# A change to a kernel

A Trainium2 kernel in raw Bass. Each change is traced through the code before it is run; then its result is given, and at the end why.

## The inputs

From the reference program:

~~~python
D_MODEL = 1024
BATCH = 1
SEQ = 256
DEPTH = 2
GRID_W = 64
N_BRANCH = 4
BRANCH_W = 256
HEAD_DIM = 64
ATT_HEADS = 4
ATT_KV_HEADS = 2
ATT_BLOCK = 128
ROPE_THETA = 10000.0
QK_EPS = 1e-6
RW_HEADS = 4
RW_DECAY_LORA = 64
RW_A_LORA = 64
RW_G_LORA = 128
RW_GN_EPS = 64e-5
RW_SIZES = (BRANCH_W, BRANCH_W, BRANCH_W, RW_DECAY_LORA, RW_DECAY_LORA, RW_A_LORA, RW_G_LORA)
RW_COLS = sum(RW_SIZES)
S5_GROUP = 16
S5_GROUPS = BRANCH_W // S5_GROUP
S5_STATE = 64
ML_HEADS = 4
ML_CHUNK = 64
ML_CONV_W = 5
IN_SIZES = (ATT_HEADS * HEAD_DIM, ATT_KV_HEADS * HEAD_DIM, ATT_KV_HEADS * HEAD_DIM, RW_COLS, BRANCH_W,
            2 * BRANCH_W, BRANCH_W, 2 * ML_HEADS, 2 * ML_HEADS, BRANCH_W)
IN_COLS = sum(IN_SIZES)
D_FF = 2816
N_EXPERTS = 8
TOP_K = 2
D_FF_EXPERT = 3584
N_DENSE = (DEPTH + 1) // 2
N_MOE = DEPTH // 2
ALPHA = (2 * DEPTH) ** 0.25
BETA = (8 * DEPTH) ** -0.25
LN_EPS = 1e-5
kernel_name = 'hybrid_gated_parallel_encoder'
~~~

The reference program's inputs, by name, type and shape:

~~~text
x: float32 [1, 256, 1024]
w_in: float32 [2, 1024, 2896]
b_in: float32 [2, 2896]
att_gq: float32 [2, 64]
att_gk: float32 [2, 64]
rw_mix: float32 [2, 2, 1088]
rw_w0: float32 [2, 2, 256]
rw_w2: float32 [2, 2, 64, 256]
rw_a0: float32 [2, 256]
rw_a2: float32 [2, 64, 256]
rw_g2: float32 [2, 128, 256]
rw_kk: float32 [2, 256]
rw_ka: float32 [2, 256]
rw_rk: float32 [2, 4, 64]
rw_ln_g: float32 [2, 256]
rw_ln_b: float32 [2, 256]
s5_lam_re: float32 [2, 2, 16, 64]
s5_lam_im: float32 [2, 2, 16, 64]
s5_log_dt: float32 [2, 2, 16]
s5_b_re: float32 [2, 16, 64, 16]
s5_b_im: float32 [2, 16, 64, 16]
s5_c_re: float32 [2, 2, 16, 16, 64]
s5_c_im: float32 [2, 2, 16, 16, 64]
s5_d: float32 [2, 256]
s5_glu_w: float32 [2, 256, 256]
s5_glu_b: float32 [2, 256]
ml_conv_w: float32 [2, 5, 512]
ml_conv_b: float32 [2, 512]
ml_ib: float32 [2, 2, 4]
ml_fb: float32 [2, 2, 4]
w_gate: float32 [2, 4, 1024, 1024]
b_gate: float32 [2, 4, 1024]
w_branch: float32 [2, 4, 256, 1024]
w_out: float32 [2, 1024, 1024]
ln1_g: float32 [2, 1024]
ln1_b: float32 [2, 1024]
ffn_w1: float32 [1, 1024, 2816]
ffn_w3: float32 [1, 1024, 2816]
ffn_w2: float32 [1, 2816, 1024]
moe_router: float32 [1, 1024, 8]
moe_w1: float32 [1, 8, 1024, 3584]
moe_w3: float32 [1, 8, 1024, 3584]
moe_w2: float32 [1, 8, 3584, 1024]
ln2_g: float32 [2, 1024]
ln2_b: float32 [2, 1024]
~~~

## The kernel

This version passes the check below. Parts that the changes do not touch are left out, as marked.

~~~python
from contextlib import ExitStack
import numpy as np
import concourse.bass as bass
from concourse import mybir
from concourse.alu_op_type import AluOpType as ALU
F32 = mybir.dt.float32
I32 = mybir.dt.int32
U32 = mybir.dt.uint32
ACT = mybir.ActivationFunctionType
AX = mybir.AxisListType.X
P = 128
T = 256
TT = T // P
# ... lines 14 to 22 left out
NE = 8
# ... lines 24 to 26 left out
CAP = 88
RING = 4
EX_RING = 7
# ... lines 30 to 57 left out
for _name, _n in [("ident", P), ("mean64", P), ("sum64", P), ("rot", P), ("cos", T), ("sin", T), ("cmask", 4 * CH),
                  ("lmask", 12 * CH), ("reset", T), ("trow", T), ("win", 2 * 3 * P), ("before", P), ("ones", P),
                  ("cap", CAP), ("eye64", CH), ("e8", NE), ("eps", 8), ("resid", 2 * P)]:
    CO[_name] = (sum(n for _, n in CO.values()), _n)
NCO = sum(n for _, n in CO.values())
def constants():
# ... lines 64 to 103 left out
    put("cap", np.broadcast_to(np.arange(CAP), (P, CAP)))
# ... lines 105 to 114 left out
def encoder(nc, A):
    with ExitStack() as ctx:
        def sb(name, shape, dt=F32):
            return ctx.enter_context(nc.sbuf_tensor(name, shape, dt))
        def sem(name):
            return ctx.enter_context(nc.semaphore(name))
        banks = [ctx.enter_context(nc.psum_tensor(f"bank{i}", [P, 512], F32)) for i in range(8)]
# ... lines 122 to 138 left out
        arena = sb("arena", [P, ARENA])
# ... lines 140 to 158 left out
        S = {n: sem(n) for n in (
# ... lines 160 to 171 left out
            "ro_logits", "ro_done", "ro_diff", "ro_exp", "sel_ready", "xg_filled", "xg_ready", "sc_filled",
            "wT_ready", "passes_ready", "rank_moved",
            "ys_ready", "yT_turned", "ys_lo", "ys_hi",
            "z_filled", "z_init", "z_added", "selw_turned", "y_part", "xs_staged", "xg_gathered",
            "xg_moved", "part_filled")}
        slot_loaded = [sem(f"slot{i}_loaded") for i in range(RING)]
        extra_loaded = [sem(f"extra{i}_loaded") for i in range(EX_RING - RING)]
# ... lines 179 to 284 left out
        extra = [area(UNIT * k, UNIT) for k in range(EX_RING - RING)]
# ... lines 286 to 288 left out
        xg, xg_next = area(12836, KT, CAP), area(13604, KT, CAP)
        ys_part, x_cols = area(14372, 2 * P), area(14628, TT, 2 * P)
        ys = area(12836, D)
        sel, selw, selwT = area(15396, TT, CAP), area(18640, TT, P), area(15780, T)
        ro = area(16036, 40, 16)
        logitsT = area(16800, T)
        CAPP = 96
        yT = area(17100, 2, KT, CAPP)
# ... lines 297 to 315 left out
        BLOCKS = EX_STEPS // EX_RING
        HIDDEN_BANK, HIDDEN_LAST = (0, 1, 0, 1, 0, 1, 4), (3, 3, 2, 2, 2, 2, 7)
        ACTIVE_H = ff_h.rearrange("p a b -> p (a b)")[:, 0:EX_RING * CAP].rearrange("p (a b) -> p a b", a=EX_RING)
        ex_slot, ex_loaded = [], []
        for m in range(EX_RING):
# ... lines 321 to 328 left out
        def _(pe):
            releases = {}
            def open_bank(name, release, count=None, bank=None):
# ... lines 332 to 339 left out
                return banks[job_at[name]]
# ... lines 341 to 450 left out
            def rwkv(L):
# ... lines 452 to 486 left out
                for dp in range(4):
                    for cp in range(2):
                        b = open_bank(("rwM", L, dp, cp), "rw_M")
                        for c in range(2):
                            ch = 2 * cp + c
# ... lines 492 to 498 left out
                for lev in range(6):
                    if lev in TOKENS_LEVEL:
                        k = TOKENS_LEVEL.index(lev)
                        for dp in range(4):
                            b = open_bank(("rwt", L, k, dp), "rw_tok")
                            for cp in range(2):
                                last = nc.tensor.transpose(b[:, cp * P:(cp + 1) * P],
                                                           (rw_BT, rw_KT)[k][:, dp, cp * P:(cp + 1) * P], ident)
# ... lines 507 to 601 left out
            def s5_read(L, n):
# ... lines 603 to 607 left out
                for k in range(4):
                    for i in range(4):
                        col = (0, 1, 2, 2)[k]
                        last = mm(banks[6 + half][32 * i:32 * i + 32, 0:T],
# ... lines 612 to 744 left out
            def dense():
# ... lines 746 to 749 left out
                def hidden(s, i, first=True):
# ... lines 751 to 753 left out
                    h_products(ring[:, i, :], banks[i % 2], None if i or not first else 1)
                def down(s, i, last_step=False):
                    pe.wait_ge(S["h_ready"], s + 1)
                    for k in range(4):
                        last = mm(banks[2 + k][:, :], ff_h[:, i, (k // 2) * P:(k // 2 + 1) * P],
                                  ring[:, i, 2 * D + (k % 2) * 512:2 * D + (k % 2 + 1) * 512],
                                  start=False, stop=last_step, skip_group_check=True)
                        if last_step and k == 1:
                            last.then_inc(S["dn_half"], 1)
                    last.then_inc(S["unit_used"], 1)
                hidden(0, 0)
                hidden(1, 1)
                all_banks_free()
                for k in range(4):
                    residual(banks[2 + k], k // 2, k % 2, False)
                down(0, 0)
                with pe.Fori(0, FF_STEPS - 2, 4) as s:
                    for i in range(4):
                        hidden(s + i + 2, (i + 2) % 4, first=False)
                        down(s + i + 1, (i + 1) % 4)
                down(FF_STEPS - 1, (FF_STEPS - 1) % 4, True)
                issued["unit_used"] += FF_STEPS
            def router():
                assert len(jobs) % RB == 0
                b = open_bank(("route",), "ro_logits")
                for kt in range(KT):
                    if kt % 2 == 0:
                        wait_xT(pe, 3, kt // 2)
                    last = mm(b[0:NE, 0:T], M("router", kt * NE, NE), xT[:, kt, :], start=(kt == 0), stop=(kt == KT - 1))
                fill(last)
                pe.wait_ge(S["ro_logits"], 1)
                b = open_bank(("logits",), "dve_freed")
                for tt in range(TT):
                    last = nc.tensor.transpose(b[:, tt * NE:(tt + 1) * NE], logitsT[0:NE, tt * P:(tt + 1) * P],
                                               ident[0:NE, 0:NE])
                fill(last)
                all_banks_free()
                for k in range(4):
                    residual(banks[4 + k], k // 2, k % 2, False).then_inc(S["z_filled"], 1)
                pe.wait_ge(S["ro_done"], 1)
                b = open_bank(("rank",), "dve_freed")
                mm(b[:, 0:NE], C("before"), ro[:, 0, 0:NE], start=True, stop=True)
                mm(b[:, NE:2 * NE], C("ones"), ro[:, 0, 0:NE], start=True, stop=False)
                mm(b[:, NE:2 * NE], C("before"), ro[:, 0, NE:2 * NE], start=False, stop=True)
                mm(b[:, 2 * NE:3 * NE], C("ones"), ro[:, 0, 0:NE], start=True, stop=False)
                fill(mm(b[:, 2 * NE:3 * NE], C("ones"), ro[:, 0, NE:2 * NE], start=False, stop=True))
            def experts():
                h0 = FF_STEPS
                used_before["experts"] = issued["unit_used"]
                pe.wait_ge(S["sel_ready"], 1)
                for g in range(2):
                    for k in range(4):
                        kt = 4 * g + k
                        last = gather(banks[g], k * CAP, lambda tt, c: x_tok[:, tt, kt * P + c:kt * P + c + STRIP])
                    last.then_inc(S["xg_filled"], 1)
                pe.wait_ge(S["passes_ready"], 1)
                passes = pe.value_load(n_pass[0:1, 0:1], min_val=1, max_val=3)
                pe.wait_ge(S["z_init"], 4)
                def turn_y(bank, at, src, dts):
                    for n, dt in enumerate(dts):
                        last = nc.tensor.transpose(bank[0:CAP, at + n * P:at + (n + 1) * P], src[:, dt, 0:CAP], ident)
                    return last
                def turn(bank, at, src):
                    for c in range(0, P, STRIP):
                        last = mm(bank[c:c + STRIP, at:at + P], src[:, c:c + STRIP], ident, start=True, stop=True)
                    return last
                def block(it, at):
                    loads = pe.snap(at * 16)
                    steps = pe.snap(at * EX_RING)
                    def hidden(s):
                        sem_, before = ex_loaded[s]
                        pe.wait_ge(sem_, loads + 16 * (before + 1))
                        pe.wait_ge(S["h_ready"], steps + (h0 + s - HIDDEN_LAST[s] + 1))
                        strips(ex_slot[s], xg, banks[HIDDEN_BANK[s]])
                    def down(s):
                        pe.wait_ge(S["h_ready"], steps + (h0 + s + 1))
                        for dt in range(KT):
                            for c in range(0, P, STRIP):
                                o = 2 * D + dt * P + c
                                last = mm(banks[2 + dt // 4][c:c + STRIP, dt % 4 * CAP:(dt % 4 + 1) * CAP],
                                          ex_slot[s][:, o:o + STRIP], ACTIVE_H[:, s, :],
                                          start=(s == 0 and dt % 4 == 0), stop=(s == EX_RING - 1),
                                          skip_group_check=True)
                        last.then_inc(S["unit_used"], 1)
                    pe.wait_ge(S["xg_moved"], it + 1)
                    hidden(0)
                    hidden(1)
# ... lines 841 to 847 stand in the diff
                        down(s)
                    pe.wait_ge(S["sel_ready"], it + 2)
                    pe.wait_ge(S["xs_staged"], at + 1)
                    for i in range(2):
                        last = gather(banks[7], i * CAP, lambda tt, c: x_cols[:, tt, i * P + c:i * P + c + STRIP])
# ... lines 853 to 858 stand in the diff
                                      selwT[0:CAP, tt * P + c:tt * P + c + STRIP], ys_part[0:CAP, :], start=True,
# ... lines 860 to 877 stand in the diff
                pe.wait_ge(S["y_part"], passes * (NE * BLOCKS) + 1)
                turn_y(banks[0], 0, yT[:, 1, :, :], range(0, 4)).then_inc(S["yT_turned"], 1)
                turn_y(banks[1], 0, yT[:, 1, :, :], range(4, 8)).then_inc(S["yT_turned"], 1)
                for k in range(4):
                    total(k)
                pe.wait_ge(S["wT_ready"], passes * NE + 1)
                for tt in range(TT):
                    for hf in range(2):
                        pe.wait_ge(S[("ys_lo", "ys_hi")[hf]], 1)
                        last = mm(banks[FINAL_BANK[2 * tt + hf]][:, :], selwT[0:CAP, tt * P:(tt + 1) * P],
                                  ys[0:CAP, hf * 512:(hf + 1) * 512], start=False, stop=True, skip_group_check=True)
                    last.then_inc(S["sc_filled"], 1)
            def gather(bank, at, cols):
                for tt in range(TT):
                    for c in range(0, P, STRIP):
                        last = mm(bank[c:c + STRIP, at:at + CAP], cols(tt, c), sel[:, tt, :], start=(tt == 0),
                                  stop=(tt == 1), skip_group_check=True)
                return last
            def strips(w, rhs, bank):
                for g in range(2):
                    for kt in range(KT):
                        for c in range(0, P, STRIP):
                            at = (g * KT + kt) * P + c
                            last = mm(bank[c:c + STRIP, g * CAP:(g + 1) * CAP], w[:, at:at + STRIP], rhs[:, kt, :],
                                      start=(kt == 0), stop=(kt == KT - 1), skip_group_check=True)
                last.then_inc(S["h_filled"], 1)
            pe.wait_ge(S["ident_loaded"], 16)
            transposed_x(0, lambda tt, hf: pe.wait_ge(S["x_loaded"], 32))
            for L in range(DEPTH):
                project(L)
                if L == 0:
                    pe.wait_ge(S["cst_loaded"], 16)
                s5_end(L)
                attention(L)
                rwkv(L)
                mlstm(L)
                branch(L, 3, range(4))
                out_projection(L)
                transposed_x(2 * L + 1, lambda tt, hf: pe.wait_ge(S["ln_z"], 4 * L + 2 * tt + hf + 1))
                if L == 0:
                    dense()
                    assert len(jobs) % RB == 0
                    transposed_x(2, lambda tt, hf: pe.wait_ge(S["ln_z2"], 2 * tt + hf + 1))
                else:
                    router()
                    experts()
        def bank_of(eng, key):
            eng.wait_ge(S["bank_filled"], filled_at[key])
            return banks[job_at[key]]
        def two(b):
            return b[:, :].rearrange("p (a b) -> p a b", a=2)
        def flat(a):
            return a.rearrange("p a b -> p (a b)")
        @block.scalar
        def _(act):
            step = stepper(act, "act_step")
            f = nc.scalar.activation
            def read_xT(call):
                if call == 0:
                    for g in (0, 2):
                        b = bank_of(act, ("xT", call, g))
                        step(nc.scalar.copy(xT[:, 2 * g:2 * g + 2, :], two(b)), "xT_ready", hold=False)
                    return
                for tt, hf in ((0, 0), (0, 1), (1, 0)):
                    b = bank_of(act, ("xT", call, tt, hf))
                    for k in range(4):
                        kt = 4 * hf + k
                        ins = f(xT[:, kt, tt * P:(tt + 1) * P], b[:, k * P:(k + 1) * P], ACT.Identity,
                                scale=ln_cols[:, call - 1, 0, kt:kt + 1], bias=ln_cols[:, call - 1, 1, kt:kt + 1])
                        if k == 3 or (tt and k == 1):
                            step(ins, "xT_ready", hold=False)
            def gate(L, br, k):
                b = bank_of(act, ("gate", L, br, k))
                act.wait_ge(S["rw_params"], L + 1)
                if br == 3 and k < 2:
                    act.wait_ge(S["mg_sum"], sums_done(L, 0, k))
                for q in range(2):
                    ins = f(gate_chunk(br, k)[:, q * T:(q + 1) * T], two(b)[:, q, :], ACT.Tanh, scale=0.5,
                            bias=small[:, 64 + 8 * br + 2 * k + q:65 + 8 * br + 2 * k + q])
                step(ins, "mg_gate", hold=False)
# ... lines 958 to 1140 left out
            def dense():
                for s in range(2):
                    gate_hidden(s, s, T, banks[s], first=True)
                for s in range(2, FF_STEPS):
                    gate_hidden(s, s, T, banks[s % 2])
# ... lines 1146 to 1150 left out
            def experts():
                act.wait_ge(S["z_filled"], 4)
                for k in range(4):
                    nc.scalar.copy(z_sum[:, k // 2, (k % 2) * 512:(k % 2 + 1) * 512], banks[4 + k][:, :])\
                        .then_inc(S["z_init"], 1)
                act.wait_ge(S["passes_ready"], 1)
                passes = act.value_load(n_pass[0:1, 0:1], min_val=1, max_val=3)
                h0 = FF_STEPS
                with act.Fori(0, passes) as ps:
                    for e in range(NE):
                        it = act.snap(ps * NE + e)
                        steps = act.snap(it * EX_STEPS)
                        at = act.snap(it * BLOCKS)
                        for s in range(EX_STEPS):
                            b = s // EX_RING
                            if s % EX_RING == 0:
# ... lines 1167 to 1170 left out
                            u = s - 2 + EX_RING
                            if u % 2 and (u >= EX_RING or e) and (u < EX_STEPS or e < NE - 1):
                                act.wait_ge(S["unit_used"], steps + (used_before["experts"] + s - 1))
                                act.dma_start(ex_slot[u % EX_RING], A["moe"][e + u // EX_STEPS, u % EX_STEPS])\
                                    .then_inc(ex_loaded[u % EX_RING][0], 16)
                            gate_hidden(h0 + s, s, CAP, banks[HIDDEN_BANK[s % EX_RING]], before=steps)
                    act.wait_ge(S["xg_gathered"], ps * (NE * BLOCKS) + NE * BLOCKS)
                act.wait_ge(S["yT_turned"], 1)
                nc.scalar.copy(ys[0:CAP, 0:512], banks[0][0:CAP, :]).then_inc(S["ys_lo"], 1)
# ... lines 1180 to 1209 left out
        def _(dve):
            step = stepper(dve, "dve_step")
            tt_, ts, stt, cp = (nc.vector.tensor_tensor, nc.vector.tensor_scalar, nc.vector.scalar_tensor_tensor,
# ... lines 1213 to 1239 left out
            def attention_out(L):
                for n in range(4):
                    h = 64 * (n % 2)
                    b = bank_of(dve, ("att", L, n))
                    step(cp(brT[h:h + 64, 0, n // 2, :], b[h:h + 64, 0:T]), "at_done")
# ... lines 1245 to 1301 left out
            def beside(L, lev):
# ... lines 1303 to 1318 left out
                if lev == ROWS_LEVEL:
                    dve.wait_ge(S["ml_ln"], L + 1)
                    step(stt(r[2], r[1], 0.0, r[2], ALU.min, ALU.subtract))
                    back = slice(None, None, -1)
# ... lines 1323 to 1332 left out
                if lev == 4:
                    b = bank_of(dve, ("mlT", L))
                    for k in range(4):
                        d = k % 2
                        dst = ml_col[:, :, 8 * (k // 2) + 2 * d:8 * (k // 2) + 2 * d + 2].rearrange("p h t -> p t h")
                        ins = cp(dst, b[:, k * 16:(k + 1) * 16].rearrange("p (t r) -> p t r", t=2)[:, :, 4 * d:4 * d + 4])
                    step(ins, "ml_col")
            def rwkv(L):
# ... lines 1341 to 1382 left out
                step(cp(rw_tot, chunked(rw_cin)[:, :, :, CH - 1]))
# ... lines 1384 to 1389 left out
                step(cp(flat(rw_cex[:, 2:4, :]), flat(rw_cin[:, 2:4, :])))
                step(cp(flat(rw_cin[:, 2:4, :]), flat(rw_kt_tmp())), "rw_cum")
                dve.wait_ge(S["rw_exp"], L + 1)
                for d in range(2):
                    r = slice(2 * d, 2 * d + 2)
# ... lines 1395 to 1399 left out
                for d in range(2):
                    r = slice(2 * d, 2 * d + 2)
# ... lines 1402 to 1411 left out
                for lev in range(6):
# ... lines 1413 to 1417 left out
                    for d in range(2):
                        if lev == 0:
                            eye, r = bc(C("eye64"), 1, 8), slice(8 * d, 8 * d + 8)
# ... lines 1421 to 1432 left out
                for s in range(NCH):
# ... lines 1434 to 1443 left out
                    for d in range(2):
                        y = rw_Y[:, :, ch[d] * CH:(ch[d] + 1) * CH]
                        src = b[:, d * P:(d + 1) * P].rearrange("p (q t) -> p q t", q=2)
                        ins = cp(y, src) if s < 2 else tt_(y, src, y, ALU.add)
# ... lines 1448 to 1480 left out
            def s5(L):
                q = lambda k: s5_q[:, k, :]
                for n in range(4):
# ... lines 1484 to 1494 left out
                    back = slice(None, None, -1) if d else slice(None)
# ... lines 1496 to 1517 left out
                for k in range(2):
                    ins = stt(s5_y[:, k, :], proj[:, U0 + k, 2:2 + T], V("s5d", k), banks[6 + k][:, 0:T], ALU.mult,
# ... lines 1520 to 1581 left out
            def read_xT(call):
                if call == 0:
                    for g in (1, 3):
                        b = bank_of(dve, ("xT", call, g))
                        step(cp(xT[:, 2 * g:2 * g + 2, :], two(b)), "xT_ready_dve", hold=False)
# ... lines 1587 to 1603 left out
            def dense_sums(tt, hf):
                if tt:
                    dve.wait_ge(S["unit_used"], used_before["dense"] + FF_STEPS)
                return banks[2 + 2 * tt + hf][:, :]
            def final_sums(tt, hf):
                dve.wait_ge(S["sc_filled"], tt + 1)
                return banks[FINAL_BANK[2 * tt + hf]][:, :]
            def norm(k, sums, scale, name=None):
                for tt in range(TT):
# ... lines 1613 to 1615 left out
                    if k == 3:
                        dve.wait_ge(S["lnp_loaded"], 16)
                        for hf in range(2):
                            o = slice(hf * 512, (hf + 1) * 512)
# ... lines 1620 to 1623 left out
                    for hf in range(2):
                        o = slice(hf * 512, (hf + 1) * 512)
# ... lines 1626 to 1629 left out
                            step(ts(x_tok[:, tt, o], sums(tt, hf), ln_mv[:, tt, 0:1], ln_rstd[:, tt:tt + 1], ALU.subtract,
                                    ALU.mult), name, hold=False)
            def gate_hidden(s, i, n, bank, before=None):
                dve.wait_ge(S["h_silu"], s + 1)
                if before is not None:
                    dve.wait_ge(S["unit_used"], s - 3 + before)
                tt_(ff_h[:, i, 0:n], ff_sl[:, i % 2, 0:n], bank[:, n:2 * n], ALU.mult).then_inc(S["h_ready"], 1)
            def dense():
                for s in range(4):
                    gate_hidden(s, s, T, banks[s % 2])
                for s in range(4, FF_STEPS):
                    gate_hidden(s, s % 4, T, banks[s % 2], used_before["dense"])
                    if s == S5_TABLES_AT[0]:
                        dve.wait_ge(S["pv2_loaded"], 16)
                        params(1)
                    if s in S5_TABLES_AT:
                        s5_tables(1, S5_TABLES_AT.index(s))
                    if s == S5_WEIGHTS_AT:
                        dve.wait_ge(S["pm2_loaded"], 16)
                        output_weights(1)
            def router():
                b = bank_of(dve, ("route",))
                R = lambda k: ro[:, k, :]
                w2_ = lambda a: a.rearrange("p (t e) -> p t e", t=2)
                step(cp(logitsT[0:NE, :], b[0:NE, 0:T]), "ro_logits", hold=False)
                b = bank_of(dve, ("logits",))
                step(cp(R(1), b[:, 0:16]), "dve_freed")
                for tt in range(TT):
                    l = R(1)[:, tt * 8:tt * 8 + 8]
                    step(nc.vector.max(R(2)[:, tt * 8:tt * 8 + 8], l))
                    step(nc.vector.max_index(ro_idx[:, tt, :], R(2)[:, tt * 8:tt * 8 + 8], l))
                step(cp(R(3), ro_idx[:, :, :].rearrange("p a b -> p (a b)")))
                m, ix = w2_(R(2)), w2_(R(3))
                step(tt_(R(4)[:, 0:2], m[:, :, 1], m[:, :, 0], ALU.subtract), "ro_diff")
                dve.wait_ge(S["ro_exp"], 1)
                step(ts(R(5)[:, 0:2], R(4)[:, 0:2], 1.0, None, ALU.add))
                step(nc.vector.reciprocal(R(5)[:, 0:2], R(5)[:, 0:2]))
                step(tt_(R(5)[:, 2:4], R(4)[:, 0:2], R(5)[:, 0:2], ALU.mult))
                e8 = bc(C("e8"), 1, 2)
                step(tt_(w2_(R(6)), e8, bc(ix[:, :, 0], 2, NE), ALU.is_equal))
                step(tt_(w2_(R(7)), e8, bc(ix[:, :, 1], 2, NE), ALU.is_equal))
                step(tt_(w2_(R(8)), w2_(R(6)), bc(R(5)[:, 0:2], 2, NE), ALU.mult))
                step(tt_(w2_(R(9)), w2_(R(7)), bc(R(5)[:, 2:4], 2, NE), ALU.mult))
                step(tt_(R(8), R(8), R(9), ALU.add))
                step(tt_(R(0), R(6), R(7), ALU.add), "ro_done")
                for dst, src in ((choice9, R(0)), (weight9, R(8))):
                    cp(dst[:, :, 0:NE], w2_(src))
                    cp(dst[:, :, NE:NE + 1], w2_(src)[:, :, 0:1])
                b = bank_of(dve, ("rank",))
                cp(rank9[:, :, 0:NE], w2_(b[:, 0:16]))
                step(cp(rank9[:, :, NE:NE + 1], w2_(b[:, 0:16])[:, :, 0:1]))
                step(ts(rank9[:, :, NE:NE + 1], rank9[:, :, NE:NE + 1], float(CAP), None, ALU.subtract))
            def count_passes():
                R = lambda k: ro[:, k, :]
                step(nc.vector.tensor_reduce(R(11)[:, 0:1], bank_of(dve, ("rank",))[:, 16:24], AX, ALU.max), "dve_freed")
                step(ts(R(11)[:, 1:2], R(11)[:, 0:1], float(CAP), 1.0, ALU.is_gt, ALU.add))
                step(ts(R(11)[:, 2:3], R(11)[:, 0:1], float(2 * CAP), None, ALU.is_gt))
                step(tt_(R(11)[:, 1:2], R(11)[:, 1:2], R(11)[:, 2:3], ALU.add))
                step(cp(n_pass[:, :], R(11)[:, 1:2]), "passes_ready", hold=False)
            def experts():
                h0 = FF_STEPS
                def choose(e):
                    for tt in range(TT):
                        if e < NE + 1:
                            ts(sel[:, tt, :], C("cap"), rank9[:, tt, e:e + 1], choice9[:, tt, e:e + 1], ALU.is_equal,
                               ALU.mult)
                        if e:
                            ins = ts(selw[:, tt, 0:CAP], C("cap"), rank9[:, tt, e - 1:e], weight9[:, tt, e - 1:e],
                                     ALU.is_equal, ALU.mult)
                        else:
                            ins = nc.vector.memset(selw[:, tt, :], 0.0)
                    ins.then_inc(S["sel_ready"], 1)
                def normed(dst, kt, src):
                    return ts(dst[:, kt, :], src, ln_cols[:, 2, 0, kt:kt + 1], ln_cols[:, 2, 1, kt:kt + 1], ALU.mult,
                              ALU.add)
                def expert(it, e):
                    steps = dve.snap(it * EX_STEPS)
                    at = dve.snap(it * BLOCKS)
                    y = yT[:, e % 2, :, :]
                    for s in range(EX_STEPS):
# ... lines 1710 to 1719 stand in the diff
                            .then_inc(S["h_ready"], 1)
                        if i < 4:
                            if s == 0:
                                dve.wait_ge(S["y_part"], at + 1)
                            for j in range(CAPP // 32):
                                ins = nc.vector.transpose(
                                    ys_part[32 * j:32 * j + 32, :].rearrange("p (n d) -> p n d", n=2)[:, :, 32 * i:32 * i + 32],
# ... lines 1727 to 1732 stand in the diff
                        for k in range(2):
                            normed(xg_next, 2 * b + k, banks[7][:, k * CAP:(k + 1) * CAP]).then_inc(S["xg_ready"], 1)
                        if b == BLOCKS - 1:
                            dve.wait_ge(S["xg_ready"], KT * it + 2 * KT)
                            cp(flat(xg), flat(xg_next)).then_inc(S["xg_moved"], 1)
                        dve.wait_ge(S["part_filled"], at + b + 1)
                        dve.wait_ge(S["z_added"], at + b + 1)
                        z = z_sum[:, :, 2 * P * b:2 * P * (b + 1)]
                        tt_(z, banks[5][:, :].rearrange("p (a d) -> p a d", a=TT), z, ALU.add).then_inc(S["z_added"], 1)
                        dve.wait_ge(S["unit_used"], steps + (used_before["experts"] + s + 1))
                        if b:
                            dve.wait_ge(S["y_part"], at + b + 1)
                        for hf in range(2):
                            src, dst = banks[2 + hf][:, 0:4 * CAP].rearrange("p (a c) -> p a c", a=4), y[:, 4 * hf:4 * hf + 4, 0:CAP]
                            ins = tt_(dst, src, dst, ALU.add) if b else cp(dst, src)
                        ins.then_inc(S["y_part"], 1)
                choose(0)
                count_passes()
                dve.wait_ge(S["sel_ready"], 1)
                nc.vector.memset(yT[:, 0, :, CAP:CAPP], 0.0)
                nc.vector.memset(flat(yT[:, 1, :, :]), 0.0).then_inc(S["y_part"], 1)
                for g in range(2):
                    dve.wait_ge(S["xg_filled"], g + 1)
                    for k in range(4):
                        ins = normed(xg, 4 * g + k, banks[g][:, k * CAP:(k + 1) * CAP])
                        ins.then_inc(S["xg_ready"], 1)
                dve.wait_ge(S["xg_ready"], KT)
                dve.wait_ge(S["z_init"], 4)
                nc.vector.memset(ro[:, 39, 0:1], 0.0).then_inc(S["xg_moved"], 1)
                nc.vector.memset(ro[:, 38, 0:1], 0.0).then_inc(S["z_added"], 1)
                passes = dve.value_load(n_pass[0:1, 0:1], min_val=1, max_val=3)
                with dve.Fori(0, passes) as ps:
                    for e in range(NE):
# ... lines 1766 to 1772 stand in the diff
            read_xT(0)
            dve.wait_ge(S["pv_loaded"], 16)
            for part in range(3):
                s5_tables(0, part)
            params(0)
            dve.wait_ge(S["cst_loaded"], 16)
            dve.wait_ge(S["pm_loaded"], 16)
            output_weights(0)
            for L in range(DEPTH):
                s5(L)
                attention(L)
                rwkv(L)
                mlstm(L)
                products(L, 3, range(4))
                norm(2 * L, lambda tt, hf: bank_of(dve, ("out", L, 2 * tt + hf))[:, :], 0.5, "ln_z")
                if L == 0:
                    dve.wait_ge(S["ln_cols_loaded"], 16)
                read_xT(2 * L + 1)
                if L == 0:
                    dense()
                    dve.wait_ge(S["dn_half"], 1)
                    norm(1, dense_sums, 1.0, "ln_z2")
                    read_xT(2)
                else:
                    router()
                    experts()
                    norm(3, final_sums, 1.0)
        @block.sync
        def _(sp):
            def load(u, end=None):
                _, src, dst = stream[u]
                if u >= RING:
                    name, value = unit_end[u - RING]
                    sp.wait_ge(S[name], value)
                sp.dma_start(dst, src).then_inc(slot_loaded[u % RING], 16)
            for tt in range(TT):
                sp.dma_start(x_tok[:, tt, :], A["x"][tt * P:(tt + 1) * P, :]).then_inc(S["x_loaded"], 16)
            u0, u1 = first_ff[0], first_ff[0] + FF_STEPS
            for s in range(FF_STEPS):
                unit_end[u0 + s] = ("unit_used", used_before["dense"] + s + 1)
            for u in range(u0 + 4):
                load(u)
            fours = A["ffn"][4:4 * (FF_STEPS // 4)].rearrange("(q i) p c -> q i p c", i=4)
            with sp.Fori(0, FF_STEPS // 4 - 1) as q:
                for i in range(4):
                    sp.wait_ge(S["unit_used"], used_before["dense"] + 4 * q + i + 1)
                    sp.dma_start(ring[:, i, :], fours[bass.ds(q, 1), i].rearrange("o p c -> p (o c)"))\
                        .then_inc(slot_loaded[i], 16)
            for u in range(u0 + 4 * (FF_STEPS // 4), first_ff[1]):
                load(u)
            sp.wait_ge(S["ml_done"], DEPTH)
            for s in range(EX_RING):
                if s >= len(extra):
                    name, value = unit_end[first_ff[1] + s - len(extra) - RING]
                    sp.wait_ge(S[name], value)
                sp.dma_start(ex_slot[s], A["moe"][0, s]).then_inc(ex_loaded[s][0], 16)
            def expert_unit(steps, s, src):
                sp.wait_ge(S["unit_used"], steps + (used_before["experts"] + s - EX_RING + 1))
                sp.dma_start(ex_slot[s % EX_RING], src).then_inc(ex_loaded[s % EX_RING][0], 16)
            def one_pass(ps):
                for e in range(NE):
                    steps = (ps * NE + e) * EX_STEPS
                    for s in range(EX_RING, EX_STEPS + (EX_RING if e < NE - 1 else 0)):
                        if s % 2 == 0:
                            expert_unit(steps, s, A["moe"][e + s // EX_STEPS, s % EX_STEPS])
            one_pass(0)
            sp.wait_ge(S["passes_ready"], 1)
            passes = sp.value_load(n_pass[0:1, 0:1], min_val=1, max_val=3)
            with sp.If(passes > 1):
                with sp.Fori(1, passes) as ps:
                    for s in range(EX_RING):
                        expert_unit(ps * (NE * EX_STEPS), s, A["moe"][0, s])
                    one_pass(ps)
            for n in range(2 * TT):
                tt, o = n // 2, slice((n % 2) * 512, (n % 2 + 1) * 512)
                sp.wait_ge(S["ln_done"], n + 1)
                sp.dma_start(A["out"][tt * P:(tt + 1) * P, o], x_tok[:, tt, o]).then_inc(S["stored"], 16)
            sp.wait_ge(S["stored"], 16 * 2 * TT)
        @block.gpsimd
        def _(pool):
# ... lines 1853 to 2003 left out
~~~

## The check

Each version is built for the chip and then run in the instruction-level simulator with its race detector on. The run must end, and the outputs must be finite and agree with the reference within bounds. A version can fail by a data race, a semaphore race, a deadlock, NaN or inf, wrong values, a read of memory that it has not written, or a refusal by the build. The simulator fills memory that was never written with NaN and refuses most reads of bytes that still belong to an earlier tile.

## Change 1, to the kernel above

~~~diff
--- before.py
+++ after.py
@@ -841,7 +841,6 @@
                     pe.wait_ge(S["y_part"], at + 1)
                     down(0)
                     hidden(2)
-                    pe.wait_ge(S["wT_ready"], it + 1)
                     down(1)
                     for s in range(2, EX_RING - 1):
                         hidden(s + 1)
@@ -853,6 +852,7 @@
                     last.then_inc(S["xg_gathered"], 1)
                     pe.wait_ge(S["ys_ready"], at + 1)
                     pe.wait_ge(S["z_added"], at + 1)
+                    pe.wait_ge(S["wT_ready"], it + 1)
                     for tt in range(TT):
                         for c in range(0, P, STRIP):
                             last = mm(banks[5][c:c + STRIP, tt * 2 * P:(tt + 1) * 2 * P],
@@ -860,18 +860,17 @@
                                       stop=True)
                     last.then_inc(S["part_filled"], 1)
                     down(EX_RING - 1)
-                def turn_selw(n):
-                    pe.wait_ge(S["sel_ready"], n)
+                def turn_selw():
+                    pe.wait_ge(S["sel_ready"], passes * NE + 1)
                     for tt in range(TT):
                         last = turn(banks[6], tt * P, selw[:, tt, :])
                     last.then_inc(S["selw_turned"], 1)
                 with pe.Fori(0, passes) as ps:
                     with pe.Fori(0, NE) as e:
                         it = pe.snap(ps * NE + e)
-                        turn_selw(it + 1)
                         with pe.Fori(0, BLOCKS) as b:
                             block(it, pe.snap(it * BLOCKS + b))
-                turn_selw(passes * NE + 1)
+                turn_selw()
                 pe.wait_ge(S["z_added"], passes * (NE * BLOCKS) + 1)
                 total = lambda k: mm(banks[FINAL_BANK[k]][:, :], ident, z_sum[:, k // 2, (k % 2) * 512:(k % 2 + 1) * 512],
                                      start=True, stop=False, skip_group_check=True)
@@ -1710,10 +1709,7 @@
                         b, i = s // EX_RING, s % EX_RING
                         bank = banks[HIDDEN_BANK[i]]
                         dve.wait_ge(S["h_silu"], steps + (h0 + s + 1))
-                        if s == 1:
-                            dve.wait_ge(S["selw_turned"], it + 1)
-                            cp(selwT[0:CAP, :], banks[6][0:CAP, 0:T]).then_inc(S["wT_ready"], 1)
-                        if s == 2:
+                        if s == EX_RING - 2:
                             choose(e + 1)
                         dve.wait_ge(S["unit_used"], steps + (used_before["experts"] + s - EX_RING + 1))
                         tt_(ACTIVE_H[:, i, :], ff_sl[:, s % 2, 0:CAP], bank[:, CAP:2 * CAP], ALU.mult)\
@@ -1727,6 +1723,14 @@
                                     yT[32 * i:32 * i + 32, 1 - e % 2, 2 * b:2 * b + 2, 32 * j:32 * j + 32])
                             if i == 3:
                                 ins.then_inc(S["ys_ready"], 1)
+                        if 0 < s < 5:
+                            r = slice(32 * (s - 1), 32 * s)
+                            for j in range(CAPP // 32):
+                                ins = nc.vector.transpose(
+                                    selwT[32 * j:32 * j + 32, :].rearrange("p (n t) -> p n t", n=TT)[:, :, r],
+                                    selw[r, :, 32 * j:32 * j + 32])
+                            if s == 4:
+                                ins.then_inc(S["wT_ready"], 1)
                         if i < EX_RING - 1:
                             continue
                         dve.wait_ge(S["xg_gathered"], at + b + 1)
@@ -1766,7 +1770,7 @@
                         expert(dve.snap(ps * NE + e), e)
                     ts(rank9, rank9, float(CAP), None, ALU.subtract).then_inc(S["rank_moved"], 1)
                     dve.wait_ge(S["rank_moved"], ps + 1)
-                dve.wait_ge(S["selw_turned"], passes * NE + 1)
+                dve.wait_ge(S["selw_turned"], 1)
                 cp(selwT[0:CAP, :], banks[6][0:CAP, 0:T]).then_inc(S["wT_ready"], 1)
                 dve.wait_ge(S["yT_turned"], 2)
                 cp(ys[0:CAP, 512:D], banks[1][0:CAP, :]).then_inc(S["ys_hi"], 1)
~~~

### Trace

1. The hunks in order.
- PE `block`: the wait `S["wT_ready"], it + 1` leaves the place before `down(1)`.
- PE `block`: the same wait now stands before the products that read `selwT` into bank 5.
- PE `turn_selw`: it runs once, after the loops, with `sel_ready` at `passes * NE + 1`. It touches `selw`, bank 6 and `selw_turned`.
- DVE `expert`: the `selw_turned` wait and the bank 6 copy at s = 1 go. `choose(e + 1)` moves from s = 2 to s = `EX_RING - 2` = 5, writing `sel` and `selw`.
- DVE `expert`: at s = 1..4, three 32x32-block transposes each go from `selw` to `selwT`, with one `wT_ready` at s = 4.
- DVE tail: the wait is now `selw_turned` at 1.

2. Layout of the transposes. With TT = 2, `selwT[32j:32j+32, :]` viewed as `p (n t)` gives t = 128, and `[:, :, r]` is [32, 2, 32]. The source `selw[r, :, 32j:32j+32]` is also [32, 2, 32]. At s = 1, r = 0:32; at s = 4, r = 96:128. The VectorE transposes 32x32 blocks independently, so slot 32j+a and token 32(s-1)+c of half n land at `selwT[32j+a, 128n + 32(s-1)+c]`. The consumer reads `selwT[0:CAP, tt * P + c:...]`, which is slot by token. All 4 x 3 x 2 = 24 blocks are covered, for partitions 0..95 and 256 columns.

3. Are source columns 88..95 ever written? `choose` writes only `selw[:, tt, 0:CAP]`, while j = 2 reads columns 64..95. `choose(0)` does `nc.vector.memset(selw[:, tt, :], 0.0)` over all 128 columns, because `selw` is `area(18640, TT, P)`. That gives zeros rather than NaN.

4. Do the extra destination rows 88..95 hit anything? `selwT` is 15780..16035. `sel` ends at 15396 + 176 = 15572, and `ro` starts at 16036. `yT` spans 17100..18635, below `selw` at 18640. The printed neighbours are clear; areas in left-out lines are not visible. The earlier copy used the same columns on rows 0..87.

5. Operand rules. Both sides are fp32 in SBUF and start at partitions 0, 32, 64 or 96. The instruction has one tensor input, so the two-input quadrant hazard does not arise. The existing `ys_part` transpose has the same [32, 2, 32] form with crossing start partitions, so the form is already accepted.

6. Which expert's weights are in `selw`? D_FF_EXPERT / 128 = 28 steps fits seven-step blocks, giving four; the lines defining `EX_STEPS` are left out. `choose(e)` fills `selw` for expert e-1. It runs at s = 5 of expert e-1 and is turned at s = 1..4 of expert e. `ys_part` in expert e comes from `yT[..., 1 - e % 2, ...]`, also expert e-1. At e = 0 of the first pass both are zeros. On pass 2, e = 0 uses `choose(8)`, which weights expert 7 with the old `rank9`, because the subtraction follows expert 7's end. The pairing is unchanged.

7. Read after write on DVE: could a transpose read `selw` stale? The Trainium skill's VectorE page warns that in-order issue does not make this safe without a semaphore. For it = 0, `dve.wait_ge(S["sel_ready"], 1)` covers `choose(0)`. For later experts, `choose` at s = 5 is followed at s = 6 by `dve.wait_ge(S["xg_gathered"], at + b + 1)`. PE increments that only after `pe.wait_ge(S["sel_ready"], it + 2)`, which is the completion of that very `choose`. The chain is closed before the next expert begins.

8. Write after read on `selw`: transposes at s = 4, then `choose` at s = 5. No semaphore wait on those transposes lies between them. The `h_silu` wait for step 5 does not imply them. The skill's PSUM page describes the VectorE queue as strict FIFO, and its VectorE page says the next op does not start until the pipe empties, so a later write trails the earlier read. The measured hazard is a read following a write, which this is not. A `sel` write also sits between the last transpose and the first `selw` write. How the race detector treats such a pair is not printed. This stays the weakest link.

9. Write after read on `selwT`: expert e's transposes overwrite what PE read for expert e-1. The last reader is block 3's bank 5 product, followed by `part_filled`. DVE waits `part_filled` at `at + b + 1` with b = 3 before leaving the expert. The tail copy is behind the same wait.

10. Does PE read `selwT` too early? The count of `wT_ready` is one per expert. At it = 0, PE waits 1; at it = 7, it waits 8. Within an expert, blocks 1..3 meet the same value already. The single increment sits on the final transpose at s = 4 and VectorE finishes in order, so it covers all twelve. The tail copy makes `passes * NE + 1`, the final PE wait.

11. `sel` written later: PE gathers with it in every block. The previous expert's last gather is closed by `xg_gathered` at b = 3, and expert 0's initial gather by `xg_filled`. New `sel` is needed by the block 0 gather, which waits `sel_ready` at it + 2. For it = 0 that is 2, reached at s = 5.

12. Does the later `choose` or `wT_ready` close a cycle? PE issues hidden(6) and down(5) before the gather; down(5) needs `h_ready` for step 5, issued after `choose`. DVE's step 5 waits for `h_silu` and an old `unit_used`, neither depending on this gather. The s = 1..4 transposes add no wait. PE reaches the moved wait with DVE past s = 5 already, since down(5) waited for its product. At s = 6 DVE sends `h_ready` before waiting for `xg_gathered` and `part_filled`, while down(6) comes after those. The order is consistent.

13. Removed block: the waits that went were DVE on `selw_turned` and PE on `sel_ready` at it + 1. The first protected `selw` from PE reads, and PE no longer reads it inside the loops. The second fed only that turn. At the end, `selw_turned` receives exactly one increment and is waited at 1. PE reads all 128 columns of `selw`, initialised in step 3, after the last `choose`, and nobody writes `selw` later. Bank 6's prior content was drained by ACT before `z_init` 4. `FINAL_BANK` is not printed, but its order against this turn is unchanged.

14. Could another engine wait on the removed increments? ACT's lines 1167 to 1170 and the Pool body are left out; nothing printed outside PE and DVE names `selw_turned`.

15. Weighing. Layout, initialisation, counts and cross-engine order all close. The riskiest new access is the `selw` read at s = 1 after `choose` on the same engine, closed by `dve.wait_ge(S["xg_gathered"], at + b + 1)` with PE's `sel_ready` at it + 2. The write after read of step 8 rests on VectorE's in-order pipe. The expected outcome is a pass, with a reported race as the leading alternative.

Verdict before the run: it passes the check (chance of passing: 87 in 100).

### Result

The version failed with a data race.

~~~text
RaceCondition: Single-core race (core 0)
WRITE(arena) without proper synchronization with prior op READ(arena) which is DVE instruction #976, but this WRITE is only synchronized with DVE instructions through #972.
Prior Instruction I-9217 : DVE StreamTranspose out=[dt.float32@arena_set+15844:[[19328, 32], [128, 2], [1, 32]]] in=[dt.float32@arena_set+1255632:[[19328, 32], [128, 2], [1, 32]]] 
Current Instruction I-9232 : DVE TensorScalarPtr out=[dt.float32@arena_set+18640:[[19328, 128], [1, 88]]] in=[dt.float32@cst_set+3584:[[4008, 128], [1, 88]], dt.float32@arena_set+16676:[[19328, 128], [1, 1]], dt.float32@arena_set+16716:[[19328, 128], [1, 1]]] op0=AluOpType.is_equal reverse0=False op1=AluOpType.mult reverse1=False apply_transpose=False is_tensor_scalar_addr=False is_scalar_tensor_tensor=False is_tensor_tensor_scan=False negate_second_output=False 
~~~

## Trying a fix

Step 8 names the pair. Prior I-9217, DVE #976, is the s = 3, j = 0 transpose reading `selw[64:96, 0:32]`; current I-9232 is `choose` writing `selw` at 18640, ordered only through #972. A repair needs a completion wait in front: `wT_ready` at `it + 1` covers all twelve transposes.

~~~diff
--- before.py
+++ after.py
@@ -1711,4 +1711,5 @@
                         dve.wait_ge(S["h_silu"], steps + (h0 + s + 1))
                         if s == EX_RING - 2:
+                            dve.wait_ge(S["wT_ready"], it + 1)
                             choose(e + 1)
                         dve.wait_ge(S["unit_used"], steps + (used_before["experts"] + s - EX_RING + 1))
~~~

The last transpose at s = 4 raises `wT_ready` to `it + 1`, so the wait puts every read of `selw` before the writes at s = 5. That increment comes earlier on the same engine and depends on nothing later, so no cycle arises. The next increment follows both this wait and PE's, through `part_filled`. The remaining risk is a second fault in left-out lines that the removed `selw_turned` wait had ordered. Chance of passing: 90 in 100.

The patched version passed the check.

Step 8 names only the transposes at s = 4, while the reported read is at s = 3; the wait covers both. The run confirms that the wait closes the reported race and that no second fault shows in the simulator; the patched version was not run on a chip. The patch cures the fault with a real completion order. It keeps all of the change and gives up any overlap of the s = 4 transposes with `choose(e + 1)`, which the VectorE hold already excludes. No other printed place needs the same wait.

## Why change 1 failed

The checker's message sets the rule for these two instructions: the write after the read on DVE needs a wait or an explicit drain. Before the change PE read `selw`, and DVE's `selw_turned` wait at s = 1 protected it. By the Trainium skill's VectorE model, the first `sel` write of `choose` starts in output quadrant 0 after a transpose into quadrant 2. It is therefore held until every earlier Vector instruction finishes, so a chip already has the order.

The trace in hindsight. Step 8 met this write after read and rested it on queue order: "so a later write trails the earlier read". By the model above that order holds on a chip here, but it is not a semaphore path, and the step admitted "How the race detector treats such a pair is not printed". It named the transposes at s = 4 and missed that those at s = 3 are unordered too. It also took "the next op does not start until the pipe empties" without the VectorE page's qualification that an op which is not held starts earlier, and it did not test whether `choose` is held.

Step 13 let the `selw_turned` wait go because PE no longer reads `selw` in the loops. DVE had become the reader, and no completion wait replaced the old one. The printed increments showed the gap: `wT_ready` at s = 4 is the only one between the last `selw` read and `choose(e + 1)`, and DVE did not wait on it. The waits on DVE's own semaphores, such as `y_part` and `rank_moved`, showed the kernel's practice.

Step 15 ranked the read in step 7 as riskiest, yet that one was closed and step 8 was not.

To carry over. When a buffer's reader moves from PE to DVE and the old handshake is removed, check that an explicit drain or a semaphore path leads from the completion of DVE's reads to its next write of the buffer, the path either by its own wait or through another engine. This checker can refuse a write after read on VectorE that has neither, even where the chip's pipeline orders the pair.
